# A change to a kernel

A Trainium2 kernel in raw Bass. Each change is traced through the code before it is run; then its result is given, and at the end why.

## The inputs

From the reference program:

~~~python
D_MODEL = 2048
BATCH = 1
SEQ = 512
DEPTH = 1
HEAD_DIM = 64
DIFF_HEADS = D_MODEL // 4 // (2 * HEAD_DIM)
FOX_HEADS = D_MODEL // 4 // HEAD_DIM
NSA_HEADS = D_MODEL // 2 // HEAD_DIM
NSA_GROUPS = 4
NSA_HPG = NSA_HEADS // NSA_GROUPS
CMP_BLOCK = 32
CMP_STRIDE = 16
CMP_HIDDEN = 256
SEL_BLOCK = 64
SEL_TOPK = 16
WINDOW = 512
QBLK = 128
NUM_BUCKETS = 32
MAX_DISTANCE = 128
N_GROUPS = 8
EXPERTS_PER_GROUP = 8
N_EXPERTS = N_GROUPS * EXPERTS_PER_GROUP
TOP_K_EXPERTS = 2
D_EXPERT = D_MODEL // 8
MOE_CHUNK = 128
RMS_EPS = 1e-6
NEG_INF = -1e30
SEL_FORCE = 1e4
D_IN = sum(SPLIT_SIZES)
D_MIX = DIFF_HEADS * 2 * HEAD_DIM + FOX_HEADS * HEAD_DIM + NSA_HEADS * HEAD_DIM
kernel_name = "hybrid_diff_fox_nsa_hmoe"
_drawn_inputs = setup_inputs
def setup_inputs(seed: int = 0) -> dict:
    key = jax.random.key(seed)
    ks = jax.random.split(key, 24)
    def nrm(k, shape, scale):
        return jax.random.normal(k, shape, jnp.float32) * scale
    return {
        "x": nrm(ks[0], (BATCH, SEQ, D_MODEL), 1.0),
        "ln1": 1.0 + nrm(ks[1], (DEPTH, D_MODEL), 0.02),
        "w_in": nrm(ks[2], (DEPTH, D_MODEL, D_IN), D_MODEL ** -0.5),
        "diff_lambda": nrm(ks[3], (DEPTH, 4, HEAD_DIM), 0.1),
        "diff_subln": 1.0 + nrm(ks[4], (DEPTH, 2 * HEAD_DIM), 0.02),
        "fox_bf": 1.0 + 3.0 * jax.random.uniform(ks[5], (DEPTH, FOX_HEADS), jnp.float32),
        "cmp_pos_k": nrm(ks[6], (DEPTH, CMP_BLOCK, HEAD_DIM), 0.1),
        "cmp_w1_k": nrm(ks[7], (DEPTH, CMP_BLOCK * HEAD_DIM, CMP_HIDDEN), (CMP_BLOCK * HEAD_DIM) ** -0.5),
        "cmp_w2_k": nrm(ks[8], (DEPTH, CMP_HIDDEN, HEAD_DIM), CMP_HIDDEN ** -0.5),
        "cmp_pos_v": nrm(ks[9], (DEPTH, CMP_BLOCK, HEAD_DIM), 0.1),
        "cmp_w1_v": nrm(ks[10], (DEPTH, CMP_BLOCK * HEAD_DIM, CMP_HIDDEN), (CMP_BLOCK * HEAD_DIM) ** -0.5),
        "cmp_w2_v": nrm(ks[11], (DEPTH, CMP_HIDDEN, HEAD_DIM), CMP_HIDDEN ** -0.5),
        "t5_table": nrm(ks[12], (NUM_BUCKETS, DIFF_HEADS + NSA_HEADS), 0.5),
        "w_out": nrm(ks[13], (DEPTH, D_MIX, D_MODEL), D_MIX ** -0.5),
        "ln2": 1.0 + nrm(ks[14], (DEPTH, D_MODEL), 0.02),
        "router_group_w": nrm(ks[15], (DEPTH, D_MODEL, N_GROUPS), D_MODEL ** -0.5),
        "router_group_b": nrm(ks[16], (DEPTH, N_GROUPS), 0.01),
        "router_expert_w": nrm(ks[17], (DEPTH, D_MODEL, N_EXPERTS), D_MODEL ** -0.5),
        "router_expert_b": nrm(ks[18], (DEPTH, N_EXPERTS), 0.01),
        "w_gate": nrm(ks[19], (DEPTH, N_EXPERTS, D_MODEL, D_EXPERT), D_MODEL ** -0.5),
        "w_up": nrm(ks[20], (DEPTH, N_EXPERTS, D_MODEL, D_EXPERT), D_MODEL ** -0.5),
        "w_down": nrm(ks[21], (DEPTH, N_EXPERTS, D_EXPERT, D_MODEL), D_EXPERT ** -0.5),
        "ln_f": 1.0 + nrm(ks[22], (D_MODEL,), 0.02),
    }
def setup_inputs(seed=0):
    import zlib
    import numpy as np
    out = dict(_drawn_inputs(seed))
    spreads = {}
    factors = {'diff_lambda': 8.0,
     'diff_subln': 13.616,
     'cmp_pos_k': 42.181,
     'router_group_b': 16.552,
     'router_expert_b': 27.818,
     'ln_f': 7.974,
     'cmp_w1_k': 2.998,
     'cmp_w2_k': 2.75,
     'cmp_pos_v': 4.65,
     'ln2': 5.193}
    for name, (base, spread) in spreads.items():
        noise = np.random.default_rng([zlib.crc32(name.encode()), seed]).standard_normal(out[name].shape)
        drawn = base * np.exp(spread * noise) if base else spread * noise
        out[name] = __import__('jax').numpy.asarray(drawn.astype(out[name].dtype))
    for name, factor in factors.items():
        out[name] = (out[name] * factor).astype(out[name].dtype)
    return out
~~~

## The kernel

This version passes the check below. Parts that the changes do not touch are left out, as marked.

~~~python
import math
from contextlib import ExitStack
import numpy as np
import concourse.bass as bass
from concourse import mybir
F32 = mybir.dt.float32
F32R = mybir.dt.float32r
BF16 = mybir.dt.bfloat16
I32 = mybir.dt.int32
U32 = mybir.dt.uint32
ALU = mybir.AluOpType
ACT = mybir.ActivationFunctionType
AX_X = mybir.AxisListType.X
P = 128
D = 2048
T = 512
NT = T // P
KT = D // P
HD = 64
# ... lines 20 to 33 left out
N_GROUPS = 8
PER_GROUP = 8
E_ALL = N_GROUPS * PER_GROUP
D_EXPERT = D // 8
# ... lines 38 to 47 left out
CAP = 64
C_IDENT = 0
C_TRI = C_IDENT + P
# ... lines 51 to 56 left out
C_IOTA = C_DIAG + P
# ... lines 58 to 67 left out
STEPS = {"diff": DIFF_STEPS, "fox": FOX_STEPS, "nsa": NSA_STEPS}
UNITS = 4
assert DIFF_HEADS == UNITS and FOX_HEADS == 2 * UNITS and GROUPS == UNITS
HEADS = [(kind, u) for kind in ("diff", "fox", "nsa") for u in range(UNITS)]
ALL = [(g, kind, HEADS[g][1], pr, qb) for g in range(len(HEADS)) for kind, pr, qb in STEPS[HEADS[g][0]]]
START = [[step[0] for step in ALL].index(g) for g in range(len(HEADS))] + [len(ALL)]
FOX0, NSA0 = START[UNITS], START[2 * UNITS]
LOOK = 3
# ... lines 76 to 92 left out
COLUMNS = column_tiles()
# ... lines 94 to 100 left out
def stagings(n, on_act):
    g, name, _ = COLUMNS[n]
# ... lines 103 to 112 left out
def fillings():
    out = [([], []) for _ in range(len(ALL))]
    for g in range(len(HEADS) - 1):
        lo, hi = max(START[g] - LOOK, 0), START[g + 1] - LOOK
        slots = [(n, half) for n in range(lo, hi) for half in range(2 if len(STEPS[HEADS[g][0]]) == NT else 1)]
# ... lines 118 to 125 left out
        slots = slots[:-1]
        tiles = range(FIRST[g + 1], FIRST[g + 2])
        turns = sum(COLUMNS[i][1] == "v" for i in tiles)
        places, at = len(slots) - turns, 0
        for j, i in enumerate(tiles):
            parts = (j + 1) * places // len(tiles) - j * places // len(tiles)
            assert parts > 0
            for a in range(parts):
                n, half = slots[at]
                out[n][half].append((i, a * KT // parts, (a + 1) * KT // parts, False))
                at += 1
            if COLUMNS[i][1] == "v":
                n, half = slots[at]
                out[n][half].append((i, KT, KT, True))
                at += 1
        assert at == len(slots)
# ... lines 142 to 149 left out
def split_parts():
    places = [(n, half) for n in range(len(ALL)) for half in range(2)]
    begins, ends = {}, {}
    for z, (n, half) in enumerate(places):
        for tile, lo, hi, turns in FILL[n][half]:
            if lo == 0:
                begins[tile] = z
            if lo < hi == KT or turns:
                ends[tile] = z
    out = {place: [] for place in places}
    for i in range(SPLIT_V, ALL_TILES):
        window = [z for z in range(ends[i - 2] + (2 if COLUMNS[i - 2][1] == "k" else 1), begins[i]) if places[z][0] < NSA0 or places[z][1] == 1]
        window = window[:-1] if len(window) > 3 else window
        for part in range(4):
            out[places[window[part * len(window) // 4]]].append((i, part))
# ... lines 165 to 168 left out
for a in range(NT + 1):
    for part in range(4):
        step = OUT_FIRST - LOOK * 2 + part if a == 0 else OUT_FIRST + NT * (a - 1) + min(part, 2)
        SPLITS[step, 1].append((ALL_TILES + a, part))
PASSES = T // CAP
PER = PER_GROUP
SLOTS = 6
CHUNKS = 3 * E_ALL
ONCE = (SLOTS,)
# ... lines 178 to 183 stand in the diff
assert 2 * CAP == P and CHUNKS % SLOTS == 0 and PER % 2 == 0
LOAD_ORDER = [(0, 0), (0, 1)] + [load for e in range(1, E_ALL - 2) for load in ((e, 0), (e, 1), (e - 1, 2))]
LOAD_ORDER += [(E_ALL - 3, 2)] + [(e, kind) for e in range(E_ALL - 2, E_ALL) for kind in range(3)]
LOAD_PLACE = {load: n for n, load in enumerate(LOAD_ORDER)}
# ... lines 188 to 192 left out
def signals_of(n):
    return 4 if any(n in pair for pair in QUARTERED) else 1
# ... lines 195 to 201 left out
def constants():
# ... lines 203 to 223 left out
    c[:, C_CANY:C_DIAG] = valid.any(-1).T
    c[:, C_DIAG:C_IOTA] = np.where(p[None, :] <= p[:, None], 0.0, NEG)
    rank = 8 * (p // 64) + p // 4 % 8 + 16 * (p % 4 + 4 * (p // 32 % 2))
    c[:, C_IOTA:C_RANK] = np.arange(CAP)
    c[:, C_RANK:C_TOK] = rank
    c[:, C_TOK:C_ROWS] = t.T
    c[:, C_ROWS:] = np.where(rank < CAP, rank, -5000.0)
# ... lines 231 to 233 left out
        self.eng, self.sem, self.base, self.reg, self.per, self.local = eng, sem, 0, None, 0, 0
# ... lines 235 to 250 left out
        self.eng, self.sem = eng, sem
# ... lines 252 to 254 left out
def bcast(ap, axis, n):
    dims = [list(x) for x in ap.ap]
    return bass.AP(ap.tensor, ap.offset, dims[:axis] + [[0, n]] + dims[axis:])
# ... lines 258 to 261 left out
def hybrid_block_moe_kernel(nc, x_in, ln1, w_in, diff_lambda, diff_subln, fox_bf, cmp_pos_k, cmp_w1_k,
# ... lines 263 to 265 left out
    with ExitStack() as ctx:
# ... lines 267 to 270 left out
        def sem(name):
            return ctx.enter_context(nc.semaphore(name))
# ... lines 273 to 275 left out
        KB = 256
        X0, HT0, MIX0, RING0, AT0, END = 0, 32 * KB, 64 * KB, 96 * KB, 128 * KB, 188 * KB
        arena, rounded = {}, {}
        for name, a, b in (("x", X0, HT0), ("ht", HT0, MIX0), ("mix", MIX0, RING0), ("ring", RING0, AT0), ("at", AT0, END)):
            place = -(-nc.sbuf_base // 32) * 32
# ... lines 281 to 320 left out
        xT = region(HT0, 2, KT, HALF)
        xg = [region(MIX0 + 8 * KB * b, D) for b in range(2)]
# ... lines 323 to 325 left out
        pick = region(RING0 + 28 * KB, PER * CAP)
# ... lines 327 to 336 left out
        iota = consts[:, C_IOTA:C_IOTA + E_ALL]
# ... lines 338 to 340 left out
        slot_of_row = consts[:, C_TRI + 3 * P:C_TRI + 3 * P + E_ALL]
# ... lines 342 to 346 left out
        at = [0]
# ... lines 348 to 379 left out
        ln2_sb = tiny(KT)
# ... lines 381 to 387 left out
        row_rstd = tiny(N_GROUPS)
        group_slots = tiny(PER)
        own_weight = [tiny(1) for _ in range(2)]
# ... lines 391 to 405 left out
        slot_hot = region(AT0 + 2 * KB, 2, NT, CAP)
# ... lines 407 to 418 left out
        banks = psum("banks", [P, 8, T])
        S = banks[:, 0:4, :].rearrange("p (a b) t -> p a b t", a=2)
        PT = banks[:, 4:6, :]
        O = banks[:, 6, :].rearrange("p (a b c) -> p a b c", a=2, b=2)
# ... lines 423 to 430 stand in the diff
        def ends_all(c, g, e8):
            return isinstance(c, int) and isinstance(g, int) and (g, e8) == (N_GROUPS - 1, PER - 1)
        def in_pieces(c, g, e8):
            return isinstance(c, int) and isinstance(g, int) and g == N_GROUPS - 1 and e8 >= PER - 2
# ... lines 435 to 443 stand in the diff
        lam_tmp = sb("lam_tmp", [P, 2, HD])
        g_tmp = sb("g_tmp", [P, 6, NT, N_GROUPS])
        r_tmp = sb("r_tmp", [P, 12, NT])
# ... lines 447 to 490 left out
        group_ready, cums_ready, row_hot_ready, rows_ready2, idx_ready = (
            sem("group_ready"), sem("cums_ready"), sem("row_hot_ready"), sem("rows_ready2"), sem("idx_ready"))
        chosen_ready, ranks_ready, most_ready = sem("chosen_ready"), sem("ranks_ready"), sem("most_ready")
# ... lines 494 to 499 stand in the diff
        ex_in = [sem(f"ex_in{s}") for s in range(FAST_SLOTS)]
        piece_in = [[sem(f"piece_in{e}_{k}") for k in range(4)] for e in (E_ALL - 2, E_ALL - 1)]
        tail_in = [sem(f"tail_in{m}") for m in range(2)]
# ... lines 503 to 534 left out
        def _(sp):
# ... lines 536 to 550 left out
            def load(n):
                if n >= RING:
                    sp.wait_ge(projected, n - RING + 1)
                at = 0
# ... lines 555 to 605 left out
            def load_quarters(pair):
                for k in range(4):
                    part = slice(k * KT // 4 * D_EXPERT, (k + 1) * KT // 4 * D_EXPERT)
                    for n in pair:
# ... lines 610 to 616 left out
                        sp.dma_start(chunk[s][:, part], sources[kind][:, e, part]).then_inc(ex_in[s], 16)
# ... lines 618 to 652 left out
            sp.wait_ge(xg_in[0], 16)
# ... lines 654 to 667 left out
            def load_pieces(pair):
                for k in range(4):
                    part = slice(k * KT // 4 * D_EXPERT, (k + 1) * KT // 4 * D_EXPERT)
                    for n in pair:
# ... lines 672 to 674 left out
                        sp.dma_start(chunk[slot_of(n)][:, part], sources[kind][:, e, part]).then_inc(piece_in[e - E_ALL + 2][k], 16)
# ... lines 676 to 708 left out
        def _(pool):
# ... lines 710 to 720 left out
            def gather(c, g, i, b):
                pool.wait_ge(idx_ready, c + 1)
                pool.wait_ge(out_landed, 16 * (c * N_GROUPS + g - 1) if not isinstance(g, int) or g > 0 else 16 * N_GROUPS * c)
                fence(c, g)
                if begins_all(c, g):
                    pool.indirect_dma_start(
                        xg[b], None, x2_dram, bass.IndirectOffsetOnAxis(ap=idx_i[:, 0:1].bitcast(U32), axis=0),
                        bounds_check=T - 1, oob_is_err=False).then_inc(xg_in[b], 16)
                nc.gpsimd.tensor_copy(g_idx[b][:], idx_i[:, bass.ds(g, 1)]).then_inc(g_copied, 1)
                if begins_all(c, g):
                    pool.wait_ge(xg_in[b], 16)
# ... lines 732 to 734 left out
                pool.indirect_dma_start(
                    xg[b], None, x2_dram, bass.IndirectOffsetOnAxis(ap=g_idx[b][:].bitcast(U32), axis=0),
                    bounds_check=T - 1, oob_is_err=False).then_inc(xg_in[b], 16)
# ... lines 738 to 763 left out
        def _(pe):
            mm = nc.tensor.matmul
# ... lines 766 to 812 left out
            def turn(n, width=P):
# ... lines 814 to 866 left out
            def scores(n):
# ... lines 868 to 874 left out
                for half in range(2):
                    rows = slice(half * HD, (half + 1) * HD)
# ... lines 877 to 885 left out
                if kind == "both":
                    W = (qb + 1) * P
                    for win in range(2):
                        for half in range(2):
                            rows = slice(half * HD, (half + 1) * HD)
# ... lines 891 to 907 left out
            def values(n):
# ... lines 909 to 922 left out
                else:
# ... lines 924 to 926 left out
                    for j, (part, kb) in enumerate(blocks):
                        for half in range(2):
                            rows = slice(half * HD, (half + 1) * HD)
# ... lines 930 to 1025 left out
            def add_logits(t):
                pe.wait_ge(x2_copied, 4 * t + 4)
                for k in range(KT):
                    ins = mm(PJ[:, t * R:(t + 1) * R], hT[:, k, t * P:(t + 1) * P], rw_sb[:, k, :],
# ... lines 1030 to 1037 left out
            def place_rows(c):
                pe.wait_ge(row_hot_ready, c + 1)
                fence(c)
                for t in range(NT):
                    ins = mm(acc[:, 2, 0:2 * N_GROUPS], row_hot[:, t, :], placed[:, t, :], start=t == 0, stop=t == NT - 1)
                ins.then_inc(rows_ready2, 1)
            def place_slots(c):
                pe.wait_ge(slots1_ready, c + 1)
                fence(c)
                for t in range(NT):
                    ins = mm(acc[:, 0, 0:E_ALL], row_hot[:, t, :], slots1[:, t, :], start=t == 0, stop=t == NT - 1)
                ins.then_inc(slots_ready, 1)
            def place_marks(c):
                pe.wait_ge(marks_ready, c + 1)
                fence(c)
                for j in range(2 * NT):
                    for side in range(2):
                        ins = mm(acc[side * CAP:(side + 1) * CAP, 1, 0:2 * E_ALL], slot_hot[:, j // NT, j % NT, :],
                                 marks[:, j // NT, j % NT, :], start=j == 0, stop=j == 2 * NT - 1)
                ins.then_inc(spread_ready, 1)
            def keep_busy(n):
                for k in range(n):
                    mm(Oflat[:, 0:P], hT[:, k % (KT // 2), 0:P], ident, start=True, stop=True)
            keep_busy(8)
            pe.wait_ge(group_ready, 1)
            for t in range(NT):
                for i in range(t + 1):
                    ins = mm(acc[:, 3, t * N_GROUPS:(t + 1) * N_GROUPS], before_b[:] if i == t else ones_b[:],
                             group_hot[:, i, :], start=i == 0, stop=i == t)
            for i in range(NT):
                ins = mm(acc[:, 3, NT * N_GROUPS:(NT + 1) * N_GROUPS], ones_b[:], group_hot[:, i, :],
                         start=i == 0, stop=i == NT - 1)
# ... lines 1070 to 1076 stand in the diff
                    ins = mm(PT[:, 1, t * E_ALL:(t + 1) * E_ALL], before_b[:] if i == t else ones_b[:],
                             chosen[:, i, :], start=i == 0, stop=i == t)
            for i in range(NT):
                ins = mm(PT[:, 0, 0:E_ALL], ones_b[:], chosen[:, i, :], start=i == 0, stop=i == NT - 1)
            ins.then_inc(ranks_ready, 1)
# ... lines 1082 to 1105 stand in the diff
                pe.wait_ge(pick_ready, done + 1)
                if first:
                    pe.wait_ge(idx_ready, c + 1)
                pe.wait_ge(xg_in[b], (c * (N_GROUPS // 2) + i) * 16 + 16)
                rows = xg[b].rearrange("r (p k) -> r k p", k=KT)
                for j in range(KT):
# ... lines 1112 to 1115 left out
                    at = last_user(TURN4, j)
                    if at is not None:
                        pe.wait_ge(xT_v if at % 2 else xT_a, copies_ahead(c, g) + (at // 2 + 1))
                    fence(c, g)
                    mm(place[TURN4[j]], rows[:, j, :], pick, start=True, stop=True).then_inc(picked, 1)
            def chunk_landed(c, g, e8, kind):
                slot = (3 * e8 + kind) % SLOTS
                before = (c - 1) * (CHUNKS // SLOTS) + g * (3 * PER // SLOTS) + (SLOT_LOADS[slot] + (3 * e8 + kind) // SLOTS)
                if isinstance(c, int):
                    n = LOAD_PLACE[g * PER + e8, kind]
                    if n in ONCE:
                        pe.wait_ge(once_in, 32)
                        return [part[:, k * D_EXPERT:(k + 1) * D_EXPERT] for part in second_gate for k in range(KT // 2)]
# ... lines 1129 to 1134 left out
            def spread_result(c, g, e8):
# ... lines 1136 to 1139 left out
                for m in range(2):
                    pe.wait_ge(y_v, e * 2 + (m + 1))
                    fence(c, g)
                    for part in (y_high, y_low):
                        for side in range(2):
                            rows = slice(side * CAP, (side + 1) * CAP)
                            ins = mm(acc[:, 2 * m + side, :], spread[e8 % 2][rows, :], part[rows, m, :],
                                     start=e8 == 0 and part is y_high, stop=e8 == PER - 1 and part is y_low)
                    if m == 0 and e8 == PER - 1:
                        ins.then_inc(first_spread, 1)
                ins.then_inc(spread_done, 1)
            def gate_up(c, g, e8):
                gate = chunk_landed(c, g, e8, 0)
# ... lines 1153 to 1170 stand in the diff
                    if j % 4 == 0 and in_pieces(c, g, e8):
                        pe.wait_ge(piece_in[e8 - PER + 2][j // 4], 32)
                    x = xT[:, 0 if fast(c) else e8 // 4, j, e8 % 4 * CAP:(e8 % 4 + 1) * CAP]
                    mm(place[0:CAP, 0:D_EXPERT], x, gate[j], start=j == 0, stop=j == KT - 1)
# ... lines 1175 to 1180 stand in the diff
                fence(c, g)
                for j in range(2):
                    ins = nc.tensor.transpose(gu_bank[e8 % 2][:, D_EXPERT + j * CAP:D_EXPERT + (j + 1) * CAP],
                                              hid[0:CAP, j:D_EXPERT:2], ident[0:CAP, 0:CAP])
                ins.then_inc(hid_transposed, 1)
            def down_product(c, g, e8):
# ... lines 1187 to 1191 left out
                for m in range(2):
                    if ends_all(c, g, e8):
                        pe.wait_ge(tail_in[m], 16)
                    for j in range(2):
                        for side in range(2):
                            ins = mm(PT[side * CAP:(side + 1) * CAP, m, :], hidT[:, j, :],
# ... lines 1198 to 1210 left out
            def group(c, g, i, b, begins, final):
                for e8 in range(PER):
                    if in_pieces(c, g, e8):
                        finish_expert(c, g, e8 - 1, begins)
                        gate_up(c, g, e8)
# ... lines 1216 to 1221 stand in the diff
                    elif not begins:
                        finish_expert(c, g - 1, PER - 1, False)
                    if e8 == PER // 2 - 1 and fast(c):
                        pick_half(g, 1)
                if final:
                    finish_expert(c, g, PER - 1, begins)
                    spread_result(c, g, PER - 1)
                elif fast(c):
# ... lines 1230 to 1236 stand in the diff
            most = pe.value_load(most_i[0:1, 0:1], min_val=0, max_val=T)
            with pe.If(most > CAP):
                with pe.Fori(1, PASSES + 1) as c:
# ... lines 1240 to 1253 left out
        def _(act):
# ... lines 1255 to 1259 left out
            def round_tile(n):
# ... lines 1261 to 1264 left out
                fn(w_high[n % 2][:, :, 0:width], ring[n % RING][:, :, 0:width], ACT.Copy).then_inc(w_rounded, 1)
# ... lines 1266 to 1268 left out
            def round_rows(t):
                for j in range(4):
                    g = 4 * t + j
                    act.wait_ge(hT_transposed, g + 1)
                    fn(hT_high[:, 4 * j:4 * j + 4, t * P:(t + 1) * P],
                       S[:, g // 2 % 2, g % 2, :].rearrange("p (a b) -> p a b", a=4), ACT.Copy).then_inc(hT_rounded, 1)
# ... lines 1275 to 1291 left out
            def take_out(n):
                g, name, _ = COLUMNS[n]
                if name == "misc":
                    act.wait_ge(projected, n + 1)
                    fn(turning[0:MISC, :], PJ[0:MISC, :], ACT.Copy).then_inc(staged_a, 1)
# ... lines 1297 to 1301 left out
                if name == "v":
                    fn(turning, PJ[:], ACT.Copy).then_inc(staged_a, 1)
# ... lines 1304 to 1312 left out
            def take_turned(n):
# ... lines 1314 to 1317 left out
                fn(v_live[g % 3].rearrange("p t n -> p (t n)"), PJ[:], ACT.Copy).then_inc(staged_a, 1)
# ... lines 1319 to 1323 left out
            fn(strip_sb[0:T5_HEADS, :], Oflat[0:T5_HEADS, 0:STRIP], ACT.Copy, scale=-1.0).then_inc(strip_copied, 1)
# ... lines 1325 to 1332 left out
            fn(fg[:].rearrange("p t n -> p (t n)"), PJ[:, 0:NT * MISC], ACT.Copy).then_inc(staged_a, 1)
            act.wait_ge(staged_a, 2)
            fn(gates, fg[:, :, FOX_HEADS:], ACT.Exp, scale=-1.0).then_inc(g_exp, 1)
# ... lines 1336 to 1339 left out
            fn(fz[:, 1], fz[:, 1], ACT.Exp, scale=-1.0).then_inc(f_exp, 1)
# ... lines 1341 to 1351 left out
            fn(negc_sb[0:FOX_HEADS, :], PT[0:FOX_HEADS, 1, :], ACT.Copy, scale=-1.0).then_inc(cum_copied_a, 1)
            act.wait_ge(gelu_in, 1)
            fn(gl_a, gl_a, ACT.Tanh, scale=math.sqrt(2 / math.pi)).then_inc(gelu_tanh, 1)
# ... lines 1355 to 1378 left out
            def copy_pT(n):
# ... lines 1380 to 1384 left out
                fn(cmp_pT if kind == "cmp" else pT[:, 0, 0:w], PT[:, 0, 0:w], ACT.Copy).then_inc(pT_copied_a, 1)
# ... lines 1386 to 1415 left out
            def round_mix(c, t):
                act.wait_ge(out_done, OUTS[START[4 * c] if c < 3 else ALL_STEPS])
                cols = slice(t * P, (t + 1) * P)
                fn(mixT_high_r[:, 4 * c:4 * c + 4, cols], mixT[:, 4 * c:4 * c + 4, cols], ACT.Copy).then_inc(mix_high, 1)
# ... lines 1420 to 1449 left out
            for u, bank in enumerate((PT[:, 0, :], PT[:, 1, :], PJ[:], Oflat)):
                act.wait_ge(diff_turned, u + 1)
                fn(mixT_high_r[:, u, :], bank, ACT.Copy).then_inc(diff_high, 1)
# ... lines 1453 to 1455 left out
            def turn_copy(g):
                t, j = divmod(g, 4)
                act.wait_ge(x2_transposed, g + 1)
                fn(hT[:, 4 * j:4 * j + 4, t * P:(t + 1) * P], turn_banks[j].rearrange("p (a b) -> p a b", a=4), ACT.Copy)\
# ... lines 1460 to 1480 left out
            def copy_picked(c, g, first):
                place = first_banks if first else whole_banks
                for j in range(0, KT, 2):
                    act.wait_ge(picked, picks_ahead(c, g) + (j + 1))
# ... lines 1485 to 1494 stand in the diff
                    act.wait_ge(acc_added, done * NT + (n + 1))
                    if not fast(c) or done or n:
                        act.wait_ge(acc_squared, done * NT + n)
                    fn(acc[:, q, :], xg[b][:, q * T:(q + 1) * T], ACT.Square, accum_out=ss4[:, q:q + 1]).then_inc(acc_squared, 1)
                act.wait_ge(f_ms, done + 1)
                fn(fms, fms, ACT.Sqrt).then_inc(f_root, 1)
            def gate(c, g, e8):
                e = c * E_ALL + g * PER + e8
                place = gu_bank[e8 % 2]
                act.wait_ge(gu_done, e + 1)
                act.wait_ge(hid_done, e)
                if e8 == 0:
                    fn(rstd_of_slot[0:CAP, :], place[0:CAP, RSTD:RSTD + PER * N_GROUPS], ACT.Copy).then_inc(rstd_copied, 1)
                    act.wait_ge(rstd_copied, c * N_GROUPS + g + 1)
                fn(silu[0:CAP, :], place[0:CAP, 0:D_EXPERT], ACT.Silu,
                   scale=rstd_of_slot[0:CAP, bass.ds(e8 * N_GROUPS + g, 1)]).then_inc(silu_done, 1)
                if ends_all(c, g, e8):
                    fn(warm, ident[:, 0:1], ACT.Sqrt)
            def take_result(c, g, e8):
                e = c * E_ALL + g * PER + e8
                act.wait_ge(spread_built, e + 1)
                for m, done in enumerate((half_down, down_done)):
                    act.wait_ge(done, e + 1)
                    fn(y_high[:, m, :], PT[:, m, :], ACT.Copy, scale=own_weight[e8 % 2]).then_inc(y_a, 1)
            def group(c, g, i, b, begins, final):
                for e8 in range(PER):
# ... lines 1521 to 1531 left out
                    if e8 == PER // 2 - 1 and fast(c):
                        copy_half(g, 1)
                if final:
                    take_result(c, g, PER - 1)
                    square_rows(c, g, b)
                elif fast(c):
                    copy_half(g + 1, 0)
                else:
# ... lines 1540 to 1546 stand in the diff
            most = act.value_load(most_i[0:1, 0:1], min_val=0, max_val=T)
            with act.If(most > CAP):
                with act.Fori(1, PASSES + 1) as c:
                    copy_picked(c, 0, True)
# ... lines 1551 to 1560 left out
        def _(dve):
# ... lines 1562 to 1571 left out
            def low_rows(t):
                for j in range(4):
                    g = 4 * t + j
                    dve.wait_ge(hT_rounded, g + 1)
                    cols = (slice(None), slice(4 * j, 4 * j + 4), slice(t * P, (t + 1) * P))
# ... lines 1577 to 1606 left out
            v.tensor_tensor(fz[:, 0], fg[:, :, 0:FOX_HEADS], bcast(bf_sb, 1, NT), ALU.add).then_inc(f_in, 1)
# ... lines 1608 to 1623 left out
            def take_out(n):
                g, name, _ = COLUMNS[n]
# ... lines 1626 to 1657 left out
            def row_max(n):
# ... lines 1659 to 1668 left out
                if kind == "cmp":
# ... lines 1670 to 1672 left out
                    v.tensor_tensor(sc, sc, bcast(cmx, 3, CMP_PAD), ALU.subtract).then_inc(max_ready, 1)
# ... lines 1674 to 1826 left out
            for m in range(NT):
                if m == NT - 2:
                    dve.wait_ge(rw_in, 32)
                    v.tensor_tensor(rw_sb, rw_sb, bcast(ln2_sb, 2, N_GROUPS + E_ALL), ALU.mult).then_inc(rw_ready, 1)
# ... lines 1831 to 1848 left out
            def first_of(onehot, cands, order, tmp, n):
                link(v.tensor_tensor(cands, cands, bcast(order, 1, NT), ALU.mult))
                link(v.tensor_reduce(tmp, cands, AX_X, ALU.max))
                link(v.tensor_tensor(onehot, cands, bcast(tmp, 2, n), ALU.is_equal))
# ... lines 1853 to 1856 left out
            v.tensor_tensor(placed[:, :, 0:N_GROUPS], g_hot, bcast(tok_m[:], 2, N_GROUPS), ALU.mult)
            v.tensor_tensor(placed[:, :, N_GROUPS:], g_hot, bcast(rstd, 2, N_GROUPS), ALU.mult)
            link(v.tensor_tensor(e_all, routed[:, :, N_GROUPS:], bcast(rstd, 2, E_ALL), ALU.mult))
# ... lines 1860 to 1862 left out
            v.tensor_tensor(row_hot, bcast(row_iota, 1, NT), bcast(grank, 2, P), ALU.is_equal).then_inc(row_hot_ready, 1)
            link(v.tensor_tensor(e_all, e_all, bcast(rb_sb[:, N_GROUPS:], 1, NT), ALU.add))
            link(v.tensor_tensor(e_log.rearrange("p t (g e) -> p t g e", g=N_GROUPS),
                                 e_all.rearrange("p t (g e) -> p t g e", g=N_GROUPS), bcast(g_hot, 3, PER_GROUP), ALU.mult))
            own, own_cand, own1, own2 = g_tmp[:, 4], g_tmp[:, 2], own_tops[:, 0], own_tops[:, 1]
            link(v.tensor_reduce(own, e_log.rearrange("p t (g e) -> p t e g", g=N_GROUPS), AX_X, ALU.add))
            def take_rows(c):
                dve.wait_ge(rows_ready2, c + 1)
                v.tensor_copy(row_rstd, acc[:, 2, N_GROUPS:2 * N_GROUPS])
                v.tensor_scalar(idx_i[:], acc[:, 2, 0:N_GROUPS], float(OUT_OF_RANGE), None, ALU.add).then_inc(idx_ready, 1)
            take_rows(0)
            v.tensor_tensor(g_tmp[:, 0], g_log, bcast(g_m, 2, N_GROUPS), ALU.subtract).then_inc(g_max, 1)
# ... lines 1875 to 1880 left out
            def by_group(out, of):
                return v.tensor_tensor(out.rearrange("p t (g e) -> p t g e", g=N_GROUPS), bcast(of, 2, N_GROUPS),
                                       bcast(g_hot, 3, PER_GROUP), ALU.mult)
# ... lines 1884 to 1889 left out
            def build_pick(c, g):
                done = c * N_GROUPS + g
                v.tensor_copy(group_slots, slot_of_row[:, bass.ds(g * PER, PER)]).then_inc(own_slots, 1)
                dve.wait_ge(own_slots, done + 1)
                v.tensor_tensor(pick.rearrange("p (e s) -> p e s", e=PER), bcast(iota, 1, PER), bcast(group_slots, 2, CAP),
                                ALU.is_equal).then_inc(pick_ready, 1)
            dve.wait_ge(ranks_ready, 1)
# ... lines 1897 to 1903 stand in the diff
                    dve.wait_ge(picked, picks_ahead(c, g) + (j + 1))
# ... lines 1905 to 1916 stand in the diff
            dve.wait_ge(g_exped, 1)
            link(v.tensor_reduce(g_sum, g_tmp[:, 1], AX_X, ALU.add))
            dve.wait_ge(e_exped, 1)
# ... lines 1920 to 1925 left out
            v.tensor_tensor(marks[:, :, :, E_ALL:], tops, bcast(wts, 3, E_ALL), ALU.mult)
            v.tensor_tensor(marks[:, :, :, 0:E_ALL], tops, bcast(bcast(rowv1, 2, E_ALL), 1, 2), ALU.mult)\
                .then_inc(marks_ready, 1)
            link(v.tensor_reduce(p_g[:, 0:1], PT[:, 0, 0:E_ALL], AX_X, ALU.max))
            link(v.scalar_tensor_tensor(p_g[:, 0:1], p_g[:, 1:2], -float(P - CAP), p_g[:, 0:1], ALU.add, ALU.max))
# ... lines 1931 to 1935 left out
            def add_rows(c, g, b):
                done = c * N_GROUPS + g
                dve.wait_ge(first_spread, done + 1)
                for q in BANK_ORDER:
                    if q == BANK_ORDER[2]:
                        dve.wait_ge(spread_done, done * PER + PER)
                    xs = xg[b][:, q * T:(q + 1) * T]
                    v.tensor_tensor(xs, xs, acc[:, q, :], ALU.add).then_inc(acc_added, 1)
            def sum_rows(c, g):
                done = c * N_GROUPS + g
                dve.wait_ge(acc_squared, done * NT + NT)
                v.tensor_reduce(fms, ss4, AX_X, ALU.add).then_inc(f_sum, 1)
                dve.wait_ge(f_sum, done + 1)
                v.tensor_scalar(fms, fms, 1.0 / D, EPS, ALU.mult, ALU.add).then_inc(f_ms, 1)
            def build_spread(c, g, e8):
                at = bass.ds(g * PER + e8, 1)
                v.tensor_copy(own_weight[e8 % 2], weight_of_slot[:, at])
                v.tensor_scalar(spread[e8 % 2], row_iota, row_of_slot[:, at], None, ALU.is_equal).then_inc(spread_built, 1)
            def hidden(c, g, e8):
# ... lines 1955 to 1957 left out
                v.tensor_tensor(hid[0:CAP, :], silu[0:CAP, :], gu_bank[e8 % 2][CAP:2 * CAP, 0:D_EXPERT], ALU.mult)\
                    .then_inc(hid_done, 1)
            def copy_hidT(c, g, e8):
                dve.wait_ge(hid_transposed, c * E_ALL + g * PER + e8 + 1)
                v.tensor_copy(hidT, gu_bank[e8 % 2][:, D_EXPERT:D_EXPERT + 2 * CAP].rearrange("p (a b) -> p a b", a=2))\
# ... lines 1963 to 1969 left out
            def last_norm(c, g, b):
                done = c * N_GROUPS + g
                dve.wait_ge(f_root, done + 1)
                v.reciprocal(frstd, fms).then_inc(f_rec, 1)
                if begins_all(c, g):
                    dve.wait_ge(lnf_in, 16)
                dve.wait_ge(f_rec, done + 1)
                v.scalar_tensor_tensor(xg[b], xg[b], frstd, lnf_sb, ALU.mult, ALU.mult).then_inc(f_out, 1)
            def group(c, g, i, b, final, begins):
# ... lines 1979 to 1984 stand in the diff
                    if in_pieces(c, g, e8):
                        build_spread(*before)
                        split_result(*before)
# ... lines 1988 to 2000 left out
                    if e8 == PER // 2 - 1 and fast(c):
                        copy_half(g, 1)
                    if not final and e8 == 4:
                        build_pick(c, g + 1)
# ... lines 2005 to 2008 left out
                if fast(c) and not final:
                    copy_half(g + 1, 0)
# ... lines 2011 to 2020 left out
            with dve.If(most > CAP):
                link(v.tensor_scalar(rowv, grank, float(CAP), None, ALU.add))
                with dve.Fori(1, PASSES + 1) as c:
                    link.loop(c - 1, 5)
                    link(v.tensor_scalar(rowv, rowv, -float(CAP), None, ALU.add))
                    link(v.tensor_scalar(rowv1, rowv, 1.0, None, ALU.add))
                    v.tensor_tensor(row_hot, bcast(cap_rows, 1, NT), bcast(rowv, 2, P), ALU.is_equal).then_inc(row_hot_ready, 1)
                    v.tensor_tensor(slots1, chosen[:], bcast(rowv1, 2, E_ALL), ALU.mult).then_inc(slots1_ready, 1)
                    v.tensor_tensor(slot_hot, bcast(bcast(iota, 1, NT), 1, 2), bcast(bcast(rowv, 2, CAP), 1, 2), ALU.is_equal)
                    v.tensor_tensor(marks[:, :, :, 0:E_ALL], tops, bcast(bcast(rowv1, 2, E_ALL), 1, 2), ALU.mult)\
# ... lines 2031 to 2066 left out
~~~

## The check

Each version is built for the chip and then run in the instruction-level simulator with its race detector on. The run must end, and the outputs must be finite and agree with the reference within bounds. A version can fail by a data race, a semaphore race, a deadlock, NaN or inf, wrong values, a read of memory that it has not written, or a refusal by the build. The simulator fills memory that was never written with NaN and refuses most reads of bytes that still belong to an earlier tile.

## Change 1, to the kernel above

~~~diff
--- before.py
+++ after.py
@@ -178,6 +178,8 @@
 FAST_SLOTS = SLOTS + 2
 HALF = PER // 2 * CAP
 BANK_ORDER = (0, 1, 2, 3)
+FIRST_PARTS = ((0, 2 * CAP), (2 * CAP, HALF))
+FIRST_MORE = len(FIRST_PARTS) - 1
 TURN4 = (0, 1, 2, 3) * 3 + (0, 2, 3, 0)
 def last_user(turn, j):
     return max((i for i in range(j) if turn[i] == turn[j]), default=None)
@@ -423,8 +425,7 @@
         PJ = banks[:, 7, :]
         acc = banks[:, 0:4, :]
         first_banks = (banks[:, 6, :], PJ, banks[:, 2, :], banks[:, 3, :])
-        def half_places(g, h):
-            return (whole_banks if h or g else first_banks, TURN4)
+        first_places = (banks[:, 6, :], banks[:, 2, :], banks[:, 3, :], banks[:, 0, :])
         RSTD = D_EXPERT + 2 * CAP
         whole_banks = (banks[:, 6, :], PJ, PT[:, 0, :], PT[:, 1, :])
         gu_bank = (PJ, banks[:, 6, :])
@@ -435,9 +436,12 @@
         def fast(c):
             return isinstance(c, int)
         def picks_ahead(c, g):
-            return g * 2 * KT if fast(c) else (c * N_GROUPS + g) * KT + N_GROUPS * KT
+            return g * 2 * KT + (FIRST_MORE * KT if g else 0) if fast(c) else (c * N_GROUPS + g) * KT + N_GROUPS * KT + FIRST_MORE * KT
         def copies_ahead(c, g):
-            return g * KT if fast(c) else (c * N_GROUPS + g) * (KT // 2) + N_GROUPS * KT // 2
+            return g * KT + (FIRST_MORE * KT // 2 if g else 0) if fast(c) else ((c * N_GROUPS + g) * (KT // 2) + N_GROUPS * KT // 2
+                                                                               + FIRST_MORE * KT // 2)
+        def half_after(g, h):
+            return h * (KT // 2) + (FIRST_MORE * KT // 2 if h and not g else 0)
         def begins_all(c, g):
             return isinstance(c, int) and isinstance(g, int) and g == 0
         unit0 = {FIRST[0] + 1: S[:, 0, 0, :], FIRST[0] + 2: S[:, 1, 0, :]}
@@ -494,6 +498,7 @@
         slots1_ready, slots_ready, marks_ready, spread_ready = (sem("slots1_ready"), sem("slots_ready"),
                                                                 sem("marks_ready"), sem("spread_ready"))
         g_copied, xg_in, out_landed = sem("g_copied"), [sem(f"xg_in{b}") for b in range(2)], sem("out_landed")
+        first_picks = sem("first_picks")
         rstd_copied, own_slots, pick_ready, picked = (sem("rstd_copied"), sem("own_slots"),
                                                            sem("pick_ready"), sem("picked"))
         xT_a, xT_v = sem("xT_a"), sem("xT_v")
@@ -1070,7 +1075,7 @@
             ins.then_inc(cums_ready, 1)
             keep_busy(3)
             place_rows(0)
-            keep_busy(16)
+            keep_busy(11)
             pe.wait_ge(chosen_ready, 1)
             for t in range(NT):
                 for i in range(t + 1):
@@ -1082,24 +1087,35 @@
             keep_busy(4)
             place_slots(0)
             keep_busy(6)
+            first_rows = xg[0].rearrange("r (p k) -> r k p", k=KT)
+            def pick_first(part, j):
+                lo, hi = FIRST_PARTS[part]
+                if j == 0:
+                    pe.wait_ge(first_picks, part + 1)
+                if part == 0 and j == 0:
+                    pe.wait_ge(idx_ready, 1)
+                    pe.wait_ge(xg_in[0], 16)
+                at = part * KT + j - len(first_places)
+                if at >= 0:
+                    pe.wait_ge(xT_v if at % 2 else xT_a, at // 2 + 1)
+                mm(first_places[j % 4][:, 0:hi - lo], first_rows[:, j, :], pick[:, lo:hi], start=True, stop=True).then_inc(picked, 1)
             def pick_half(g, h):
                 pe.wait_ge(pick_ready, g + 1)
-                pe.wait_ge(idx_ready, 1)
-                pe.wait_ge(xg_in[g % 2], g // 2 * 16 + 16)
-                place, turn = half_places(g, h)
                 rows = xg[g % 2].rearrange("r (p k) -> r k p", k=KT)
+                if not h:
+                    pe.wait_ge(xg_in[g % 2], g // 2 * 16 + 16)
                 for j in range(KT):
-                    if (h or g) and j == TURN4.index(0):
+                    if j == TURN4.index(0):
                         pe.wait_ge(hid_done, g * PER + PER // 2 * h)
-                    if (h or g) and j == TURN4.index(2):
+                    if j == TURN4.index(2):
                         pe.wait_ge(y_v, 2 * (g * PER + PER // 2 * h - 1) - 1)
-                    if (h or g) and j == TURN4.index(3):
+                    if j == TURN4.index(3):
                         pe.wait_ge(y_v, 2 * (g * PER + PER // 2 * h - 1))
-                    i = last_user(turn, j)
+                    i = last_user(TURN4, j)
                     if i is not None:
-                        pe.wait_ge(xT_v if i % 2 else xT_a, copies_ahead(0, g) + h * 8 + i // 2 + 1)
+                        pe.wait_ge(xT_v if i % 2 else xT_a, copies_ahead(0, g) + half_after(g, h) + i // 2 + 1)
                     slots = pick[:, h * HALF:(h + 1) * HALF]
-                    mm(place[turn[j]][:, 0:HALF], rows[:, j, :], slots, start=True, stop=True).then_inc(picked, 1)
+                    mm(whole_banks[TURN4[j]][:, 0:HALF], rows[:, j, :], slots, start=True, stop=True).then_inc(picked, 1)
             def pick_rows(c, g, i, b, first):
                 done = c * N_GROUPS + g
                 place = first_banks if first else whole_banks
@@ -1153,18 +1169,25 @@
                 up = chunk_landed(c, g, e8, 1)
                 place = gu_bank[e8 % 2]
                 picks = e8 // (PER // 2) if fast(c) and e8 % (PER // 2) == 0 else None
-                done = copies_ahead(c, g) + (picks or 0) * (KT // 2)
+                done = copies_ahead(c, g)
+                if picks:
+                    done += half_after(g, picks)
+                if begins_all(c, g) and any(e8 * CAP == lo for lo, _ in FIRST_PARTS[1:]):
+                    picks, done = -1, KT // 2
                 if e8 == 0 and not fast(c):
                     pe.wait_ge(xT_a, done + 8)
                     pe.wait_ge(xT_v, done + 8)
-                if picks is not None:
+                if picks is not None and (g or e8 >= PER // 2):
                     i = max(j for j in range(KT) if TURN4[j] == 1)
                     pe.wait_ge(xT_v if i % 2 else xT_a, done + i // 2 + 1)
                 fence(c, g)
-                if e8 == 0:
+                def root_of_slots():
                     for i in range(PER):
-                        mm(place[0:CAP, RSTD + i * N_GROUPS:RSTD + (i + 1) * N_GROUPS], pick[:, i * CAP:(i + 1) * CAP], row_rstd,
-                           start=True, stop=True)
+                        ins = mm(place[0:CAP, RSTD + i * N_GROUPS:RSTD + (i + 1) * N_GROUPS], pick[:, i * CAP:(i + 1) * CAP],
+                                 row_rstd, start=True, stop=True)
+                    return ins
+                if e8 == 0 and not begins_all(c, g):
+                    root_of_slots()
                 for j in range(KT):
                     if picks is not None:
                         pe.wait_ge(xT_v if j % 2 else xT_a, done + j // 2 + 1)
@@ -1175,6 +1198,9 @@
                     ins = mm(place[CAP:2 * CAP, 0:D_EXPERT], x, up[j], start=j == 0, stop=j == KT - 1)
                     if begins_all(c, g) and e8 < len(QUARTERED) and j % 4 == 3 and j < KT - 1:
                         ins.then_inc(quarter_used, 1)
+                if e8 == 0 and begins_all(c, g):
+                    pe.wait_ge(pick_ready, 1)
+                    ins = root_of_slots()
                 ins.then_inc(gu_done, 1)
             def turn_hidden(c, g, e8):
                 pe.wait_ge(hid_done, c * E_ALL + g * PER + e8 + 1)
@@ -1216,6 +1242,9 @@
                         continue
                     gate_up(c, g, e8)
                     if begins_all(c, g) and e8 == 0:
+                        for part in range(1, len(FIRST_PARTS)):
+                            for j in range(KT):
+                                pick_first(part, j)
                         place_marks(c)
                     if e8:
                         finish_expert(c, g, e8 - 1, begins)
@@ -1230,7 +1259,8 @@
                     pick_half(g + 1, 0)
                 else:
                     pick_rows(c, g + 1, i + b, 1 - b, False)
-            pick_half(0, 0)
+            for j in range(KT):
+                pick_first(0, j)
             for g in range(N_GROUPS):
                 group(0, g, g // 2, g % 2, g == 0, g == N_GROUPS - 1)
             pe.wait_ge(most_ready, 1)
@@ -1485,10 +1515,14 @@
                     fn(xT[:, :, j, :], place[TURN4[j]].rearrange("p (h s) -> p h s", h=2), ACT.Copy, scale=ln2_sb[:, j:j + 1])\
                         .then_inc(xT_a, 1)
             def copy_half(g, h):
-                place, turn = half_places(g, h)
                 for j in range(0, KT, 2):
-                    act.wait_ge(picked, picks_ahead(0, g) + h * KT + j + 1)
-                    fn(xT[:, 0, j, :], place[turn[j]][:, 0:HALF], ACT.Copy, scale=ln2_sb[:, j:j + 1]).then_inc(xT_a, 1)
+                    act.wait_ge(picked, picks_ahead(0, g) + 2 * half_after(g, h) + j + 1)
+                    fn(xT[:, 0, j, :], whole_banks[TURN4[j]][:, 0:HALF], ACT.Copy, scale=ln2_sb[:, j:j + 1]).then_inc(xT_a, 1)
+            def copy_first(part):
+                lo, hi = FIRST_PARTS[part]
+                for j in range(0, KT, 2):
+                    act.wait_ge(picked, part * KT + j + 1)
+                    fn(xT[:, 0, j, lo:hi], first_places[j % 4][:, 0:hi - lo], ACT.Copy, scale=ln2_sb[:, j:j + 1]).then_inc(xT_a, 1)
             def square_rows(c, g, b):
                 done = c * N_GROUPS + g
                 for n, q in enumerate(BANK_ORDER):
@@ -1540,7 +1574,8 @@
                     copy_picked(c, g + 1, False)
             act.wait_ge(e_diff, 1)
             fn(r_tmp[:, 4], r_tmp[:, 3], ACT.Exp).then_inc(e_exped, 1)
-            copy_half(0, 0)
+            for part in range(len(FIRST_PARTS)):
+                copy_first(part)
             for g in range(N_GROUPS):
                 group(0, g, g // 2, g % 2, g == 0, g == N_GROUPS - 1)
             act.wait_ge(most_ready, 1)
@@ -1897,7 +1932,16 @@
             v.scalar_tensor_tensor(slots1, ranks, 1.0, chosen[:], ALU.add, ALU.mult).then_inc(slots1_ready, 1)
             dve.wait_ge(slots_ready, 1)
             link(v.tensor_scalar(slot_of_row, acc[:, 0, 0:E_ALL], -1.0, None, ALU.add))
-            build_pick(0, 0)
+            v.tensor_copy(group_slots, slot_of_row[:, 0:PER]).then_inc(own_slots, 1)
+            dve.wait_ge(own_slots, 1)
+            pick_by_slots = pick.rearrange("p (e s) -> p e s", e=PER)
+            for lo, hi in FIRST_PARTS:
+                es = slice(lo // CAP, hi // CAP)
+                v.tensor_tensor(pick_by_slots[:, es, :], bcast(iota, 1, es.stop - es.start),
+                                bcast(group_slots[:, es], 2, CAP), ALU.is_equal).then_inc(first_picks, 1)
+            es = slice(HALF // CAP, PER)
+            v.tensor_tensor(pick_by_slots[:, es, :], bcast(iota, 1, PER - es.start), bcast(group_slots[:, es], 2, CAP),
+                            ALU.is_equal).then_inc(pick_ready, 1)
             def copy_picked(c, g, first):
                 place = first_banks if first else whole_banks
                 for j in range(1, KT, 2):
@@ -1905,12 +1949,17 @@
                     v.tensor_scalar(xT[:, :, j, :], place[TURN4[j]].rearrange("p (h s) -> p h s", h=2), ln2_sb[:, j:j + 1], None,
                                     ALU.mult).then_inc(xT_v, 1)
             def copy_half(g, h):
-                place, turn = half_places(g, h)
                 for j in range(1, KT, 2):
-                    dve.wait_ge(picked, picks_ahead(0, g) + h * KT + j + 1)
-                    v.tensor_scalar(xT[:, 0, j, :], place[turn[j]][:, 0:HALF], ln2_sb[:, j:j + 1], None, ALU.mult)\
+                    dve.wait_ge(picked, picks_ahead(0, g) + 2 * half_after(g, h) + j + 1)
+                    v.tensor_scalar(xT[:, 0, j, :], whole_banks[TURN4[j]][:, 0:HALF], ln2_sb[:, j:j + 1], None, ALU.mult)\
                         .then_inc(xT_v, 1)
-            copy_half(0, 0)
+            def copy_first(part):
+                lo, hi = FIRST_PARTS[part]
+                for j in range(1, KT, 2):
+                    dve.wait_ge(picked, part * KT + j + 1)
+                    v.tensor_scalar(xT[:, 0, j, lo:hi], first_places[j % 4][:, 0:hi - lo], ln2_sb[:, j:j + 1], None, ALU.mult)\
+                        .then_inc(xT_v, 1)
+            copy_first(0)
             link(v.tensor_tensor(cand2, tops, bcast(ranks, 1, 2), ALU.mult))
             link(v.tensor_reduce(rank_f[:], cand2, AX_X, ALU.add))
             v.tensor_tensor(slot_hot, bcast(bcast(iota, 1, NT), 1, 2), bcast(rank_f[:], 3, CAP), ALU.is_equal)
@@ -1979,6 +2028,8 @@
                 for e8 in range(PER):
                     before = None if e8 == 0 and begins else (c, g, e8 - 1) if e8 else (c, g - 1, PER - 1)
                     if begins_all(c, g) and e8 == 0:
+                        for part in range(1, len(FIRST_PARTS)):
+                            copy_first(part)
                         take_marks(c)
                     if before:
                         copy_hidT(*before)
~~~

### Trace

1. Hunks in order.
 - Constants: `FIRST_PARTS` = ((0,128),(128,256)), `FIRST_MORE` = 1.
 - Banks: `half_places` goes; `first_places` = banks 6, 2, 3, 0.
 - Counters: `picks_ahead`, `copies_ahead` shifted by 16 and 8; new `half_after`.
 - New semaphore `first_picks`.
 - PE: `keep_busy(16)` becomes 11 (bank 6).
 - PE: new `pick_first`; `pick_half` always uses `whole_banks` (6, 7, 4, 5).
 - PE `gate_up`: new copy waits, and the rstd matmuls move to the end for expert 0.
 - PE `group`: part 1 picked after expert 0's `gate_up`, before `place_marks`.
 - PE main: `pick_first(0, j)` replaces `pick_half(0, 0)`.
 - ACT: `copy_half` recounted, `copy_first`, both parts before the groups.
 - DVE: `build_pick(0,0)` becomes three writes of `pick`; `copy_first(0)` early, part 1 inside `group`.

2. Counts. Part 0 gives `picked` 1..16, part 1 17..32; half 1 of group 0 begins at 2*half_after(0,1) = 2*(8+8) = 32. Group 1 begins at picks_ahead = 32+16 = 48, which is 16+16+16. On the copy side, `copies_ahead(0,1)` = 16+8 = 24 per engine, equal to 8+8+8. Group 7 gives 7*32+16 = 240 and 7*16+8 = 120; the later passes start at 8*32+16 = 272 picks for c=1, g=0 by (8+0)*16+128+16 = 272. All agree.

3. The DVE's three writes of `pick`. `group_slots` is copied with `own_slots` going to 1, awaited by `dve.wait_ge(own_slots, 1)`; later `build_pick(0,1)` awaits 2. The slices are experts 0:2, 2:4, 4:8, which cover all 8. `first_picks` reaches 1 then 2, and `pick_ready` 1. Each read has its own wait: `pe.wait_ge(first_picks, part + 1)` for the parts, `pe.wait_ge(pick_ready, 1)` before `root_of_slots`. Closed.

4. Part 0's banks on entry. Is bank 0 free? `place_slots` wrote `acc[:, 0, 0:E_ALL]`, and the DVE reads it into `slot_of_row`, then `group_slots`, then `first_picks`. The chain through `link` and `own_slots` puts that read before the PE passes `first_picks` ≥ 1. Bank 2 was read by `take_rows` before `idx_ready`, which j = 0 awaits. Bank 3's reader is on unprinted lines, but bank 3 was a pick target before, behind a later point of the same DVE program. Bank 6 held only PE junk from `keep_busy`. Closed as far as printed.

5. Reuse of banks among the picks. `at = part * KT + j - 4`. Part 0, j=4: at=0, `xT_a` ≥ 1, the ACT copy of j=0 in bank 6. Part 0, j=15: at=11, `xT_v` ≥ 6, the copy of j=11. Part 1, j=0: at=12, `xT_a` ≥ 7, the copy of part 0's j=12. Part 1, j=12: at=24, `xT_a` ≥ 13, part 1's j=8. Part 1, j=14: at=26, `xT_a` ≥ 14, j=10. Part 1, j=15: at=27, `xT_v` ≥ 14, j=11. Reuse inside the picks is right. At the end, the copies of part 1's j=12..15 (`xT_a` 15 and 16, `xT_v` 15 and 16) are still unawaited by the PE.

6. Expert 0's `gate_up`. picks = 0, done = 0; the guard `(g or e8 >= PER // 2)` is false, so no early wait on a bank-7 copy. It writes `gu_bank[0]` = PJ = bank 7, which is not in `first_places`, so that omission is sound. Per j it awaits `xT` copy j//2+1 up to 8 on both engines, so part 0 is wholly copied. `root_of_slots` writes rows 0:64, columns 384:448 of bank 7 after both products have stopped. The Trainium skill's PSUM page says a first matmul's flag clears the written bits, not data, so the finished sums stay. `gu_done` sits on the last of these, and MATMULs complete in program order. Closed.

7. What follows in `group` for e8 = 0: part 1's 16 picks into banks 6, 2, 3, 0, then `place_marks(0)`, then e8 = 1's `gate_up`. `finish_expert(c, g, e8 - 1, begins)` for expert 0 comes only after `gate_up` of expert 1. Question: who frees bank 6 for `gate_up(0,0,1)`, since `gu_bank[1]` = `banks[:, 6, :]`?
 - Last pick in bank 6: part 1, j=12 (12 % 4 = 0), columns 0:128.
 - Its reader: ACT, `act.wait_ge(picked, part * KT + j + 1)` = 29, then the copy to `xT[:, 0, 12, 128:256]`, whose completion is `xT_a` = 15.
 - Writer: `mm(place[0:CAP, 0:D_EXPERT], x, gate[j], start=j == 0, ...)`, rows 0:64, columns 0:256 of bank 6, and then rows 64:128 for `up`.

8. Waits in `gate_up` for e8 = 1: `picks = e8 // 4 if fast(c) and e8 % 4 == 0 else None` gives None; `any(e8 * CAP == lo ...)` tests 64 == 128, false. So picks stays None and there is no `xT` wait. `in_pieces` is for the last group only. Expert 1 reads columns 64:128, part 0, so its operand is ready; only the destination bank is unguarded. The first wait on part 1's copies comes at e8 = 2 (2*64 = 128): done = 8, `xT_a` ≥ 8+j//2+1.

9. Could another wait order it? `place_marks` awaits `marks_ready`, which the DVE gives before the groups, and before its own `copy_first(1)`. Its matmuls, into bank 1, awaits nothing from ACT's part 1. `chunk_landed(0,0,1,…)` awaits weight landings; its lines for this expert are partly left out, and so is `fence`, but the loads printed are DMAs issued by SP with semaphores `ex_in`, and the quarter signalling is `quarter_used` from the PE itself. Nothing printed makes those depend on `xT_a` = 15. `hid_done` of expert 0, which would imply ACT had passed its part 1 copies (ACT runs both `copy_first` before `gate`), is awaited in `turn_hidden`, placed after this `gate_up`. The highest known `xT_a` is 14, from step 5. So the PE write and the ACT read of bank 6 have no order.

10. How did the earlier code avoid this? The whole half was picked before expert 0, and expert 0's loop awaited all 16 copies, so bank 6 was free by expert 1. The split moved a pick into bank 6 after that point without a wait. Same bank, same quadrants 0 to 3, same columns: the PSUM page calls two engines there at once a collision, and says to guard by bank and quadrant.

11. Other late readers. j=13 in bank 2 and j=15 in bank 0 are DVE copies, j=14 in bank 3 ACT's. The next writers are `spread_result` matmuls, behind `y_v`, which the DVE raises after its part 1 copies. ACT's `y_a` work follows its copies too, and the PE awaits products of expert 0 that came after them. Closed on printed order.

12. Deadlock? ACT's part 1 copies await picks 17..31, which the PE issues after expert 0 without needing `silu`. The PE in part 1 awaits `xT_v` ≥ 7..14, and the DVE runs `copy_first(1)` at the head of its group 0, with its work before that waiting on earlier ACT signals (`e_exped` precedes ACT's `copy_first`). No cycle in the printed lines.

13. Weighing. Counters, operands and the moved rstd matmuls close. One fault remains: bank 6 is rewritten by expert 1's gate product while ACT's copy of part 1, j=12 may still read it. Sixteen mark matmuls lie between, so timing may hide wrong values, but no semaphore orders the pair and a race detector would report it. The forecast is a data race on PSUM bank 6.

Verdict before the run: it fails with a data race (chance of passing: 10 in 100).

### Result

The version failed with a data race.

~~~text
PsumBankConflict: PSUM bank conflict (core 0): PE WRITE(banks) and the earlier Activation READ(banks) both use PSUM bank 6, partitions 0-31, and nothing orders them: the earlier instruction is Activation instruction #590 and engine PE is only synchronized with Activation instructions through #589.
Prior Instruction I-17172 : ACT Activation wait:S[picked]>=29 out=[dt.float32@ht_region_set+3200:[[8192, 128], [1, 128]]] in=[dt.float32@banks_set+3072:[[4096, 128], [1, 128]], 0, dt.float32@small_set+597:[[896, 128], [1, 1]], 0] func=ActivationFunctionType.Copy  update:S[xT_a]++1
Current Instruction I-6869 :  PE Matmult wait:S[ex_in3]>=16 out=[dt.float32@banks_set+3072:[[4096, 64], [1, 256]]] in=[dt.float32@at_region_set+11264:[[15360, 128], [1, 256]], dt.float32@ht_region_set+64:[[8192, 128], [1, 64]]] start_tensor_calc=True stop_tensor_calc=False tile_size=(128, 64) tile_position=(0, 0) 
~~~

## Trying a fix

Steps 7 to 9 found this fault. `picked` >= 29 marks part 1, j=12; its ACT copy reads bank 6 and raises `xT_a` to 15. The I-6869 matmul is expert 1's first gate product, known to follow only #589, not #590. Expert 1 needs `xT_a` >= 15 first.

~~~diff
--- before.py
+++ after.py
@@ -1175,4 +1175,7 @@
                 if begins_all(c, g) and any(e8 * CAP == lo for lo, _ in FIRST_PARTS[1:]):
                     picks, done = -1, KT // 2
+                if begins_all(c, g) and e8 == 1:
+                    i = max(j for j in range(KT) if j % len(first_places) == 0)
+                    pe.wait_ge(xT_a, FIRST_MORE * KT // 2 + i // 2 + 1)
                 if e8 == 0 and not fast(c):
                     pe.wait_ge(xT_a, done + 8)
~~~

The maximum is j=12, so the new wait is for 8 + 6 + 1 = 15, after the last copy out of bank 6. That copy needs only pick 29, issued before expert 1, so no cycle arises. No increment changes. Banks 2, 3 and 0 appear ordered through `y_v`; the remaining risk is a hidden second fault in left-out lines such as those of `finish_expert`. Chance of passing: 88 in 100.

The patched version passed the check.

The pass shows that the added wait closes the race and that the check finds no later fault in the two-part order; the patched version was not run on a chip. It cures the fault and keeps the whole change. It gives up only the overlap of expert 1's products with ACT's copy of part 1's j = 12, since `pick_first(1, 14)` already awaits `xT_a` ≥ 14. The same wait could stand in `group`, right after `place_marks(c)`.

## Why change 1 failed

The rule is from the Trainium skill's PSUM page: two engines at once in one PSUM bank and quadrant collide, whatever the columns, so the order has to come from a semaphore. Before the change the whole half was picked ahead of expert 0, and expert 0's loop awaited all 16 copies. On a chip such an overlap raises `PSUM_COLLISION` with wrong reads; the matmuls between may usually hide it (not run).

The trace in hindsight. The forecast was right, by the real cause. Steps 7 to 9 decided it.

Step 8, "The first wait on part 1's copies comes at e8 = 2", holds only for the waits in `gate_up`; read of the whole PE program it is false: `pick_first(1, 4)` has `at` = 16 and already waits `xT_a` ≥ 9, part 1's j = 0, as step 5 implies. Step 10, "same columns", is false: the copy reads 0:128, the gate product writes 0:256.

Step 9 rested partly on unseen `fence` and `chunk_landed` lines. The message settles that they do not order this pair. Steps 4, 11 and 12 left doubts about unprinted lines; the patched version keeps the two-part order and passed, so the check found no race or deadlock there.

To carry over. When a batch of matmuls is split and part of it moves behind a consumer whose loop used to await every copy, find for each PSUM bank the last copy out of it and check that the next matmul into that bank is ordered after that copy, by a wait for its count or by one that implies it, even where its operands come from the earlier part.
